# A change to a kernel

A Trainium2 kernel in raw Bass. Each change is traced through the code before it is run; then its result is given, and at the end why.

## The inputs

From the reference program:

~~~python
D_MODEL = 2048
BATCH = 1
SEQ = 512
DEPTH = 1
DEC_BATCH = 8
DEC_SEQ = 4
PAST_LEN = 4096
PAGE_SIZE = 128
S5_WIDTH = D_MODEL // 2
S5_GROUP = 16
S5_GROUPS = S5_WIDTH // S5_GROUP
S5_STATE = 64
DT_MIN = 1e-3
DT_MAX = 1e-1
POOL_WIDTH = D_MODEL // 2
POOL_WINDOWS = (2, 4, 8, 16)
POOL_GROUPS = len(POOL_WINDOWS)
POOL_GROUP_WIDTH = POOL_WIDTH // POOL_GROUPS
POOL_BUF = max(POOL_WINDOWS) - 1
IN_WIDTH = S5_WIDTH + POOL_WIDTH + 2 * D_MODEL
PEER_KEYS = 128
PEER_EXPERTS = PEER_KEYS * PEER_KEYS
PEER_HEADS = 8
PEER_QDIM = 256
PEER_HALF = PEER_QDIM // 2
PEER_TOPK = 16
PEER_BLOCK = 128
N_MOD = 6
EPS = 1e-6
kernel_name = "hybrid_s5_pool_peer_adaln_step"
~~~

The reference program's inputs, by name, type and shape:

~~~text
x_prompt: float32 [1, 512, 2048]
x_sample: float32 [8, 4, 2048]
state_s5_re: float32 [1, 8, 64, 64]
state_s5_im: float32 [1, 8, 64, 64]
state_pool: float32 [1, 8, 15, 1024]
c_prompt: float32 [1, 2048]
c_sample: float32 [8, 2048]
w_ada: float32 [1, 2048, 12288]
b_ada: float32 [1, 12288]
g_norm1: float32 [1, 2048]
g_norm2: float32 [1, 2048]
w_in: float32 [1, 2048, 6144]
s5_a_re: float32 [1, 64, 64]
s5_a_im: float32 [1, 64, 64]
s5_log_dt: float32 [1, 64]
s5_b_re: float32 [1, 64, 64, 16]
s5_b_im: float32 [1, 64, 64, 16]
s5_c_re: float32 [1, 64, 16, 64]
s5_c_im: float32 [1, 64, 16, 64]
s5_d: float32 [1, 1024]
w_glu: float32 [1, 1024, 1024]
b_glu: float32 [1, 1024]
w_pool: float32 [1, 4, 256, 256]
pool_scale: float32 [1, 1024]
w_proj_a: float32 [1, 1024, 2048]
w_proj_b: float32 [1, 1024, 2048]
w_out: float32 [1, 2048, 2048]
peer_wq: float32 [1, 2048, 2048]
peer_keys: float32 [1, 8, 2, 128, 128]
peer_u: float32 [1, 16384, 2048]
peer_v: float32 [1, 16384, 2048]
g_final: float32 [2048]
~~~

## The kernel

This version passes the check below. Parts that the changes do not touch are left out, as marked.

~~~python
import math
from contextlib import ExitStack
import numpy as np
import concourse.bass as bass
from concourse import mybir
F32 = mybir.dt.float32
U32 = mybir.dt.uint32
ALU = mybir.AluOpType
ACT = mybir.ActivationFunctionType
AX = mybir.AxisListType
P = 128
D = 2048
KD = D // P
T = 512
SEQS, STEPS = 8, 4
NS = SEQS * STEPS
TP = T // 2
NP = (TP + NS, TP)
# ... lines 19 to 21 left out
G, GC, ST = 64, 16, 64
L = 64
CHUNKS = TP // L
NB, NA = 4, 8
BUF = 15
# ... lines 27 to 30 left out
HEADS, TOPK = 8, 16
# ... lines 32 to 40 left out
SLAB = 2048
RING = 0
HT = RING + 4 * SLAB
MG = HT + KD * NP[0]
UA = MG + KD * NP[0]
UB = (UA + KW * NP[0], UA + KW * NP[1])
E = UA + 2 * KW * NP[0]
BB = E + 7168
CT = BB + 2048
US = CT + 2048
PH = US + 512
# ... lines 52 to 75 left out
WIDE1, WIDE2, WIDE_GT2 = MG, PH + 2048, E
KT, SEL = PH, PH + 2048
# ... lines 78 to 83 left out
REST_EX, REST_SUMS = H0 + 256, BT + 256
HID = (HT, E)
OWN_SUM = E + 4096
GATE_BUFS = BB
LATE_SUM = UA
# ... lines 89 to 96 stand in the diff
WEIGH = (128 + LEAD, 256 + LEAD, 288 + LEAD)
FIN_END = (288 + 131, 288 + 262)
STEPS_END = 288 + 262 + 32
SEMS = """consts_in c_in vec_in s5par_in h0_in c_zeroed c_weights_in b_weights_in x_in xb_in wpool_in pool_in
silu_done pair_full pair_free product_done acc_free ada_free staged h_ready y_done y_free act_step
dve_step dve_to_act act_to_dve mods_ready col_ready ua_ready ub_ready bb_ready s5_done y_ready z_ready
# ... lines 103 to 106 left out
class Count:
    def __init__(self, start=0):
        self.n = start
    def step(self, k=1):
        self.n += k
        return self.n
class Own:
    def __init__(self, eng, sem, start=0):
        self.eng, self.sem, self.count = eng, sem, Count(start)
    def did(self, instruction):
        instruction.then_inc(self.sem, 1)
        self.count.step()
# ... lines 119 to 123 left out
def bc(ap, axis, count):
    ap = ap.unsqueeze(axis)
    shape = list(ap.shape)
    shape[axis] = count
    return ap.to_broadcast(shape)
# ... lines 129 to 133 left out
V_OF = {v_at(g, d): (g, d) for g in range(GROUPS) for d in range(KD)}
# ... lines 135 to 160 left out
def layer(nc, i_, o_):
    with ExitStack() as ctx:
        A = ctx.enter_context(nc.sbuf_tensor("arena", [P, ARENA], F32))
        ps = ctx.enter_context(nc.psum_tensor("banks", [P, 4096], F32))
# ... lines 165 to 172 left out
        def V(off, n):
            return A[:, off:off + n]
        def V3(off, a, b):
            return V(off, a * b).rearrange("p (a b) -> p a b", a=a)
        def V4(off, a, b, c):
            return V(off, a * b * c).rearrange("p (a b c) -> p a b c", a=a, b=b)
# ... lines 179 to 183 left out
        mod = V3(MOD, MODS, C9)
        cT = V3(CS, KD, C9)
        ada_rows = V(AR, 128)
        ss, rstd = V(SS, 3), V(SS + 8, 3)
        bank = [ps[:, 512 * j:512 * j + 512] for j in range(8)]
        ACC, ADA, YBANK = (bank[0], bank[1]), bank[2], bank[7]
# ... lines 190 to 195 stand in the diff
        slab8 = [V3(RING + SLAB * j, 8, 256) for j in range(4)]
        hT, mT, uaT, ubT, ybT, yaT, outT = ([V3(off[p], k, NP[p]) for p in range(2)] for off, k in (
            ((HT, HT), KD), ((MG, MG), KD), ((UA, UA), KW), (UB, KW), (YB, KW), (YA, KW), (OUT, KD)))
        wpool = [V3(WPOOL[p], 8, 256) for p in range(2)]
        x1, xn = ([V3(off[p], TILES[p], D) for p in range(2)] for off in (X1, XN))
        tabc, tabs, coef = V4(E, NB, NA, L), V4(E + 2048, NB, NA, L), V4(E + 4096, NB, NA, L)
        coefS = V(E + 6144, 1024)
        BBT = (V3(BB, NA, 128), V3(BB + 1024, NA, 128))
        CTT = (V3(CT, NA, 128), V3(CT + 1024, NA, 128))
        ustage = V3(US, NA, L)
        W1, W2, W3, W4 = (V(PH + 512 * j, 512) for j in range(4))
        HB = [(V(PH + 2048 + 1024 * j, 512), V(PH + 2560 + 1024 * j, 512)) for j in range(2)]
        abr, abi, crr, cri, hlr, hli = (V(AB + 32 * j, 32) for j in range(6))
        h0 = (V(H0, 256), V(H0 + 256, 256))
# ... lines 210 to 212 left out
        c_wide = (V3(MG + 3328, NA, 128), V3(MG + 4352, NA, 128))
        b_nat = (V3(MG + 5376, 32, GC), V3(MG + 5888, 32, GC))
        b_wide = (V3(MG + 6400, 32, 32), V3(MG + 7424, 32, 32))
        out_prompt_rows, out_sample_rows = V(PH + 1024, 1024), V(PH + 1024, 1024)
        def piece(p, j):
            return V(PH + NP[p] * j, NP[p])
        def sig(p, j):
            return V(PH + NP[p] * (2 + j), NP[p])
# ... lines 221 to 242 left out
        def _(sp):
            def blocks(name):
                return i_[name].rearrange("(k p) n -> p k n", p=P)
            w_in, w_ada, w_out, w_q = (blocks(n) for n in ("w_in", "w_ada", "w_out", "peer_wq"))
# ... lines 247 to 249 left out
            def slab(src, products, user="product_done"):
# ... lines 251 to 254 left out
                dst = V(RING + SLAB * (n % 4), SLAB)
                if len(src.shape) == 3:
                    dst = dst.rearrange("p (a b) -> p a b", a=src.shape[1])
                sp.dma_start(dst, src).then_inc(ring_full[n % 4], 16)
                free_at.append((user, used[user].step(products)))
            def whole(w, m):
                slab(w[:, :, 128 * m:128 * m + 128], 1)
# ... lines 262 to 282 left out
            for name, rows in (("g_norm1", KD), ("g_norm2", KD), ("b_glu", KW), ("pool_scale", KW), ("s5_d", KW)):
                sp.dma_start(A[r:r + rows, vec_rows + 128:vec_rows + 256], i_[name].rearrange("(m q) -> m q", q=P)
                             ).then_inc(s["vec_in"], 16)
                r += rows
            for m in range(12):
                whole(w_ada, m)
            load_x(0)
            for m in range(12, GT1):
                whole(w_ada, m)
            used["product_done"].step()
            for p in range(2):
                if p == 0:
                    for m in range(KD):
                        whole(w_in, m)
                        whole(w_ada, GT1 + m)
                    sp.wait_ge(s["col_ready"], 2)
                    sp.dma_start(A[0:SEQS * BUF, POOLROWS:POOLROWS + W], i_["state_pool"].rearrange("s r c -> (s r) c")
# ... lines 300 to 302 left out
                else:
                    for m in range(KW):
                        whole(w_in, m)
                    for hd in range(HEADS):
                        whole(w_q, 2 * hd)
# ... lines 308 to 316 stand in the diff
                    sp.wait_ge(s["s5_done"], 2)
                    sp.dma_start(wpool[1], i_["w_pool"].rearrange("g (k p) n -> p (g k) n", p=P)
                                 ).then_inc(s["wpool_in"], 16)
                    sp.wait_ge(s["state_rows"], 2)
                    for k, name in enumerate(("new_s5_re_prompt", "new_s5_im_prompt")):
                        sp.dma_start(o_[name].rearrange("(i g) q -> i (g q)", g=2),
                                     A[0:32, PH + 128 * k:PH + 128 * k + 128]).then_inc(s["prompt_out"], 16)
                    sp.dma_start(o_["new_pool_prompt"], out_prompt_rows[0:BUF, :]).then_inc(s["prompt_out"], 16)
                used["product_done"].step(8)
                for m in range(8):
                    half(w_pb, m)
                    if p == 0:
                        whole(w_ada, SC2 + m)
                for i in range(8):
                    whole(w_in, KD + 2 * i)
                    if p == 0:
                        whole(w_ada, SC2 + 8 + i)
                    whole(w_in, KD + 2 * i + 1)
                    half(w_pa, i)
                for m in range(KD):
                    whole(w_out, m)
                    if p == 0:
                        whole(w_ada, GT2 + m)
# ... lines 340 to 377 left out
        def _(pool):
# ... lines 379 to 384 left out
            for k, name in enumerate(("state_s5_re", "state_s5_im")):
                rows = i_[name].rearrange("(u s) (i g) q -> u (s i) (g q)", u=2, g=2)
                for u in range(2):
                    dma(h0_rows[k][:, u, :], rows[u]).then_inc(s["h0_in"], 16)
            for k, name in enumerate(("s5_b_re", "s5_b_im")):
                dma(b_nat[k], i_[name].rearrange("(i g) q c -> (g q) i c", g=2)).then_inc(s["b_weights_in"], 16)
# ... lines 391 to 400 left out
            for k, name in enumerate(("new_s5_re_sample", "new_s5_im_sample")):
                rows = o_[name].rearrange("(u s) (i g) q -> u (s i) (g q)", u=2, g=2)
                for u in range(2):
                    dma(rows[u], V(PH + 256 + 256 * k + 128 * u, 128)).then_inc(s["state_out"], 16)
            for q in range(SEQS):
                dma(o_["new_pool_sample"][q, BUF - STEPS:BUF, :],
                    out_sample_rows[STEPS * q:STEPS * q + STEPS, :]).then_inc(s["state_out"], 16)
# ... lines 408 to 426 left out
            def rows_in(rows, src):
                r = free()
                dma(buf[r][0:rows, :], src).then_inc(buf_full[r], 16)
# ... lines 430 to 460 left out
        def _(pe):
            mm, flip = nc.tensor.matmul, nc.tensor.transpose
            pairs, slabs = Count(), Count()
            acc, ada_, h_in, yfree, stages = Count(), Count(), Count(), Count(), Count()
            pe.sem_inc(s["y_done"], 2)
            def turn(items):
                pe.wait_ge(s["pair_free"], pairs.step())
                for out, in_ in items:
                    last = flip(out, in_, ident[0:in_.shape[0], 0:in_.shape[0]])
                last.then_inc(s["pair_full"], 1)
            def pair():
                return PAIR[pairs.n % 2]
# ... lines 473 to 476 left out
            def product(weights, src, blocks):
                n = src.shape[2]
                out = ACC[acc.n % 2][:, 0:n]
                pe.wait_ge(s["acc_free"], acc.step())
                for k, (w, b) in enumerate(zip(weights, blocks)):
                    last = mm(out, w, src[:, b, :], start=k == 0, stop=k == len(blocks) - 1)
                last.then_inc(s["product_done"], 1)
            def main16(src):
                j = arrived()
                product([slab16[j][:, k, :] for k in range(16)], src, range(16))
# ... lines 487 to 490 left out
            def ada_turn():
                pe.wait_ge(s["ada_free"], ada_.step())
                return mm(ADA[:, 128:128 + C9], ada_rows, fold[:, 0:C9], start=True, stop=True)
            def ada():
                j = arrived()
                ada_turn()
                for k in range(KD):
                    q = k % 4
                    last = mm(ADA[32 * q:32 * q + C9, 0:128], cT[:, k, :], slab16[j][:, k, :],
                              start=k < 4, stop=k >= KD - 4)
                last.then_inc(s["product_done"], 1)
# ... lines 502 to 510 left out
            mm(ADA[:, 0:128], ada_rows, ada_rows, start=True, stop=True)
# ... lines 512 to 514 left out
            X, Z = pair()
# ... lines 516 to 518 left out
            X, Z = pair()
# ... lines 520 to 523 left out
            for k in range(2):
                X, Z = pair()
                turn([((X, Z)[a // 4][:, 128 * (a % 4):128 * (a % 4) + 128], c_wide[k][:, a, :]) for a in range(NA)])
            pe.wait_ge(s["bb_ready"], 1)
            for k in range(2):
                X, Z = pair()
                turn([((X, Z)[a // 4][:, 128 * (a % 4):128 * (a % 4) + 128],
                       b_wide[k][:, 4 * a:4 * a + 4, :].rearrange("p a b -> p (a b)")) for a in range(NA)])
            for m in range(12):
                ada()
            ada_turn().then_inc(s["product_done"], 1)
            def rows_to_columns(src, k):
                X, Z = pair()
                turn([(X[:, 128 * t:128 * t + 128], src[:, t, 128 * k:128 * k + 128]) for t in range(src.shape[1])])
            def columns_to_rows(src, k, wide=None):
# ... lines 539 to 581 stand in the diff
                    X, Z = pair()
                    turn([((X, Z)[k // 4][:, 128 * (k % 4):128 * (k % 4) + 128], slab16[j][:, 8 * half + k, :])
                          for k in range(8)])
            def gt2_turn(rows):
                pe.wait_ge(s["expand_ready"], 3)
                off = WIDE_GT2 + (0 if rows == 128 else 2048)
                for q in range(2):
                    X, Z = pair()
                    turn([((X, Z)[k // 4][0:rows, 128 * (k % 4):128 * (k % 4) + 128],
                           V(off + rows * (8 * q + k), rows)) for k in range(8)])
            def mixer(p):
# ... lines 593 to 607 left out
                for m in range(8):
                    main16(hT[p])
                    if p == 0:
                        ada()
                    main16(hT[p])
                    main8(yaT[p])
                pe.wait_ge(s["merged_ready"], p + 1)
                for m in range(KD):
                    main16(mT[p])
# ... lines 617 to 620 left out
                    if p == 1 and m in GT2_TURNS:
                        gt2_turn(128 if m == GT2_TURNS[0] else NS)
            def scores(hd, j, p, reads):
                X, Z = pair()
                pe.wait_ge(s["pair_free"], pairs.step())
                pe.wait_ge(s["acc_free"], reads + 2)
                for t in range(TILES[p]):
                    last = mm(X[:, 128 * t:128 * t + 128], qT[j][:, 128 * t:128 * t + 128],
                              V(KT + 128 * (2 * hd + j), 128), start=True, stop=True)
                last.then_inc(s["pair_full"], 1)
            pe.wait_ge(s["xn_ready"], 1)
            for k in range(KD):
                rows_to_columns(x1[0], k)
            pe.wait_ge(s["col_ready"], 2)
            for m in range(KD):
                main16(hT[0])
# ... lines 637 to 642 stand in the diff
            X, Z = pair()
            turn([((X, Z)[a // 4][0:NS, 128 * (a % 4):128 * (a % 4) + 128], ubT[0][:, a, TP:TP + NS])
                  for a in range(NA)])
            pe.wait_ge(s["pool_in"], 16)
            X, Z = pair()
            turn([((X, Z)[a // 4][:, 120 * (a % 4):120 * (a % 4) + 120],
                   A[0:SEQS * BUF, POOLROWS + 128 * a:POOLROWS + 128 * a + 128]) for a in range(NA)])
# ... lines 650 to 658 left out
            for m in range(3):
                main16(hT[1])
            pe.wait_ge(s["xn_ready"], 3)
            for k in range(KD):
                rows_to_columns(xn[0], k)
                if k % 4 == 3:
                    main16(hT[1])
            main16(hT[1])
            pe.wait_ge(s["expand_ready"], 2)
            for k in range(KD):
                columns_to_rows(mT[0], k, V3(WIDE2, KD, 128))
            pe.wait_ge(s["keys_laid"], 1)
            for hd in range(HEADS):
                main16(mT[0])
                main16(mT[0])
                scores(hd, 0, 0, acc.n - 1)
                main16(hT[1])
# ... lines 676 to 681 stand in the diff
            X, Z = pair()
            turn([((X, Z)[a // 4][0:BUF, 128 * (a % 4):128 * (a % 4) + 128], ubT[1][:, a, TP - BUF:TP])
                  for a in range(NA)])
            mixer(1)
            pe.wait_ge(s["out_ready"], 2)
            for k in range(KD):
# ... lines 688 to 701 left out
            def dense(m):
                j = arrived()
                free_bank(m)
                if m in U_OF:
                    rows = mT[1]
                else:
                    rows = hid[V_OF[m][0] % 2]
                for k in range(KD):
                    last = mm(dense_out(m), slab16[j][:, k, :], rows[:, k, :], start=k == 0, stop=k == KD - 1)
                last.then_inc(s["dense_done"], 1)
# ... lines 712 to 725 left out
            pe.wait_ge(s["pair_free"], pairs.n + 2)
            def one_hots(q):
# ... lines 728 to 730 left out
                for i in range(4):
                    last = mm(GATE[q % 4][:, 128 * i:128 * i + 128], hot[q % 2][0][:, i, :], hot[q % 2][1][:, i, :],
                              start=True, stop=True)
                last.then_inc(s["g_made"], 1)
# ... lines 735 to 752 left out
            for d in range(KD - 4, KD):
                pe.wait_ge(s["sum_read"], 7 * PER + d + 1)
                last = late_rows(d, 0, GATE)
            last.then_inc(s["rows_made"], 1)
            for d in range(KD):
                last = late_rows(d, 1, ROWS)
            last.then_inc(s["rows_made"], 1)
            pe.wait_ge(s["acc_ready"], 1)
            pe.wait_ge(s["fold_read"], 1)
            for n in range(4):
                last = mm(GATE[n][0:NS, :], fold, own_sum[:, 512 * n:512 * n + 512], start=True, stop=True)
            last.then_inc(s["rows_made"], 1)
        @block.scalar
        def _(act):
            fn = nc.scalar.activation
            products, acc, adas, pairs = Count(), Count(), Count(1), Count()
# ... lines 769 to 772 left out
            def accumulated(n):
                act.wait_ge(s["product_done"], products.step())
                return ACC[(acc.step() - 1) % 2][:, 0:n]
            def read(out, func, **kw):
                src = accumulated(out.shape[1])
                fn(out, src, func, **kw).then_inc(s["acc_free"], 1)
            def ada(m, rows=True):
                act.wait_ge(s["product_done"], products.step())
# ... lines 781 to 793 left out
            cr = A[0:C9, c_rows:c_rows + D]
            fn(cr, cr, ACT.Silu).then_inc(s["silu_done"], 1)
# ... lines 796 to 798 left out
            dt, lr, ph, phabs = (V(PH + 64 + 32 * j, 32) for j in range(4))
            act.wait_ge(s["dve_to_act"], from_dve.step())
            fn(dt, dt, ACT.Exp).then_inc(s["act_to_dve"], 1)
            act.wait_ge(s["dve_to_act"], from_dve.step())
# ... lines 803 to 808 left out
            def rooted():
                act.wait_ge(s["dve_to_act"], from_dve.step())
# ... lines 811 to 814 left out
            ada(GT1, rows=False)
            act.wait_ge(s["ada_free"], adas.n)
            act.sem_inc(s["mods_ready"], 1)
            for m in range(KW):
                read(uaT[0][:, m, :], ACT.Copy)
                ada(GT1 + m)
            done("ua_ready")
            fn(ustage, uaT[0][:, :, 0:L], ACT.Copy).then_inc(s["staged"], 1)
            for m in range(KW):
                read(ubT[0][:, m, :], ACT.Copy)
                ada(GT1 + KW + m)
            done("ub_ready")
# ... lines 827 to 837 stand in the diff
                                fn(ustage[:, :, 0:NS], uaT[0][:, :, TP:TP + NS], ACT.Copy).then_inc(s["staged"], 1)
            def piece_out(p, j):
                act.wait_ge(s["piece_done"], pieces.step())
                read(piece(p, j), ACT.Copy)
            def mixer(p):
# ... lines 843 to 845 left out
                for m in range(KW):
                    read(yaT[p][:, m, :], ACT.Sigmoid, bias=bgluT[:, m:m + 1])
                done("glu_ready")
                for m in range(KW):
                    read(ybT[p][:, m, :], ACT.Copy, scale=pscaleT[:, m:m + 1])
# ... lines 851 to 856 left out
                for i in range(8):
                    if i > 1:
                        act.wait_ge(s["piece_done"], pieces.n)
                    read(sig(p, 2 * (i % 2)), ACT.Sigmoid)
                    if p == 0:
                        ada(SC2 + 8 + i)
                    read(sig(p, 2 * (i % 2) + 1), ACT.Sigmoid)
# ... lines 864 to 887 left out
            def query(j, p, before):
                act.wait_ge(s["pair_full"], before)
# ... lines 890 to 904 left out
            fn(ustage, uaT[1][:, :, 0:L], ACT.Copy).then_inc(s["staged"], 1)
# ... lines 906 to 918 left out
            act.dma_start(gt2_rows[1][0:NS], gt2S[0:NS]).then_inc(s["gt2_saved"], 16)
# ... lines 920 to 979 left out
            last = STEPS_END
# ... lines 981 to 987 left out
        def _(dve):
# ... lines 989 to 992 left out
            pf = Own(dve, s["pair_free"], 2)
            full, acc = Count(), Count(2)
            dve.sem_inc(s["pair_free"], 2)
# ... lines 996 to 998 left out
            def take():
                X, Z = PAIR[full.n % 2]
                dve.wait_ge(s["pair_full"], full.step())
                return X, Z
# ... lines 1003 to 1008 left out
            def act_back():
                dve.wait_ge(s["act_to_dve"], from_act.step())
# ... lines 1011 to 1019 left out
            def add(a, k):
# ... lines 1021 to 1023 left out
                else:
                    dve.wait_ge(s["buf_used"], last_add.n)
                    v.scalar_tensor_tensor(out=own_sum, in0=row, scalar=wts[a][:, k:k + 1], in1=own_sum,
                                           op0=ALU.mult, op1=ALU.add).then_inc(s["buf_used"], 1)
# ... lines 1028 to 1036 left out
            def weigh(a):
# ... lines 1038 to 1040 left out
                ex, w3 = (x[:, 0:n].rearrange("p (h k) -> p h k", k=TOPK) for x in (expo, wts[a]))
# ... lines 1042 to 1073 left out
            def own_tokens():
# ... lines 1075 to 1082 left out
                for a in range(3):
                    for k in range(128 if a < 2 else 32):
                        add(a, k)
# ... lines 1086 to 1099 left out
            X, _ = take()
            pf.did(cp(V(CS, KD * C9), X[:, 0:KD * C9]))
            signal("col_ready")
            X, Z = take()
            did(cp(V(BT, MODS), X[:, 0:MODS]))
            pf.did(cp(vecs, Z[:, 0:56]))
            signal("mods_ready")
            dve.wait_ge(s["s5par_in"], 48)
            did(cp(A[0:32, par_rows + 256:par_rows + 384].rearrange("p (g q) -> p g q", g=2),
                   bc(A[0:32, par_rows + 384:par_rows + 386], 2, ST)))
            signal("rows_laid")
# ... lines 1111 to 1125 stand in the diff
            then(tt(t1, aim, dt, ALU.mult))
            then(ts(q, t1, 1.0 / (2.0 * math.pi), None, ALU.mult))
            then(ts(q, q, ROUND, None, ALU.add))
            then(ts(q, q, -ROUND, None, ALU.add))
            for part in TWO_PI:
                then(v.scalar_tensor_tensor(out=t1, in0=q, scalar=-part, in1=t1, op0=ALU.mult, op1=ALU.add))
# ... lines 1132 to 1141 left out
            then(tt(den, t1, t2, ALU.add))
            did(v.reciprocal(den, den))
            did(ts(q, abr, -1.0, None, ALU.add))
# ... lines 1145 to 1148 left out
            did(tt(t4, q, aim, ALU.mult))
            settle()
            did(tt(fre, t1, t2, ALU.add))
            did(tt(fim, t3, t4, ALU.subtract))
            settle()
            did(tt(fre, fre, den, ALU.mult))
# ... lines 1155 to 1177 stand in the diff
                X, Z = take()
                did(ts(V(CT + 1024 * k, 512), X, (1.0, -1.0)[k], None, ALU.mult))
                pf.did(ts(V(CT + 1024 * k + 512, 512), Z, (1.0, -1.0)[k], None, ALU.mult))
            for k in range(2):
                X, Z = take()
                did(cp(V(BB + 1024 * k, 512), X))
                pf.did(cp(V(BB + 1024 * k + 512, 512), Z))
# ... lines 1185 to 1188 left out
            def normalise(src, dst):
                n = src.shape[1]
                then(ts(ss[:, 0:n], ss[:, 0:n], 1.0 / D, EPS, ALU.mult, ALU.add))
# ... lines 1192 to 1194 left out
                for t in range(n):
                    did(ts(dst[:, t, :], src[:, t, :], rstd[:, t:t + 1], None, ALU.mult))
                signal("xn_ready")
            def modulate(dst, p, sc, sh):
                for k in range(KD):
                    X, Z = take()
                    done = did if p == 0 else pf.did
                    done(ts(dst[:, k, 0:TP], X[:, 0:TP], mod[:, sc + k, 0:1], mod[:, sh + k, 0:1], ALU.mult, ALU.add))
                    if p == 0:
                        pf.did(cp(dst[:, k, TP:], X[:, TP:TP + NS]))
# ... lines 1205 to 1233 left out
            while n < L:
                w1, w2 = V3(PH + 1024, 32, n), V3(PH + 2048, 32, n)
# ... lines 1236 to 1238 left out
                did(tt(tc[:, :, n:2 * n], w1, w2, ALU.subtract))
                settle()
                did(tt(w1, tc[:, :, 0:n], pi, ALU.mult))
                then(tt(w2, tsn[:, :, 0:n], pr, ALU.mult))
                did(tt(tsn[:, :, n:2 * n], w1, w2, ALU.add))
# ... lines 1244 to 1247 left out
                did(tt(pw[0], pw[2], pw[3], ALU.subtract))
# ... lines 1249 to 1251 left out
            did(cp(V3(E + 4096, 32, L), bc(lr, 2, L)))
            did(cp(V3(E + 6144, 32, NS), bc(lr, 2, NS)))
            did(v.memset(V(HL, 64), 0.0))
            settle()
            did(v.memset(V3(E + 4096, 32, L)[:, :, 0:1], 0.0))
            did(v.memset(V3(E + 6144, 32 * SEQS, STEPS)[:, :, 0:1], 0.0))
            settle()
            ydone, ylast, yout = Count(), Count(2), Count(1)
            def carry(hr, hi, cr, ci, w, br, bi):
                did(tt(w[0], br, hr, ALU.mult))
                did(tt(w[1], bi, hi, ALU.mult))
                did(tt(w[2], br, hi, ALU.mult))
                did(tt(w[3], bi, hr, ALU.mult))
                settle()
# ... lines 1266 to 1280 stand in the diff
                did(tt(w3, w3, w4, ALU.subtract))
                settle()
                did(tt(first(w1), first(w1), cr, ALU.add))
                did(tt(first(w3), first(w3), ci, ALU.add))
                settle()
                did(v.tensor_tensor_scan(w2, cf, w1, 0.0, ALU.mult, ALU.add))
                did(v.tensor_tensor_scan(w4, cf, w3, 0.0, ALU.mult, ALU.add))
                settle()
                dve.wait_ge(s["y_done"], ydone.step())
                did(tt(view(w1), view(w2), cos, ALU.mult))
                did(tt(view(w3), view(w4), sin, ALU.mult))
                did(tt(view(hi), view(w4), cos, ALU.mult))
                settle()
                did(tt(hr, w1, w3, ALU.subtract))
                did(tt(view(w4), view(w2), sin, ALU.mult))
                settle()
                did(tt(hi, hi, w4, ALU.add))
                settle()
                did(cp(save[0], save[2](hr)))
                did(cp(save[1], save[2](hi)))
                dve.sem_inc(s["h_ready"], 1)
                settle()
            def outputs(chunk_columns, n):
                did(tt(W1[:, 0:NA * n].rearrange("p (a n) -> p a n", a=NA), chunk_columns, bc(dT, 2, n), ALU.mult))
                settle()
                dve.wait_ge(s["y_done"], ylast.step(4))
                tt(chunk_columns, W1[:, 0:NA * n].rearrange("p (a n) -> p a n", a=NA),
                   YBANK[:, 0:NA * n].rearrange("p (a n) -> p a n", a=NA), ALU.add).then_inc(s["y_free"], 1)
                dve.wait_ge(s["y_free"], yout.step())
            def chunks(p):
                for c in range(CHUNKS):
# ... lines 1312 to 1318 stand in the diff
                             (hlr[:, col], hli[:, col],
                              lambda w: w.rearrange("p (a t) -> p a t", a=NA)[:, :, L - 1]))
                        if b == 0 and c > 0:
                            outputs(uaT[p][:, :, L * c - L:L * c], L)
                        if p == 1 and b % 2:
                            steps(AFTER_HEADS + 2 * c + b // 2 + 1)
            dve.wait_ge(s["ua_ready"], 1)
            chunks(0)
            abrS, abiS = bc(abr, 2, SEQS), bc(abi, 2, SEQS)
            def by_state(w):
                return w.rearrange("p (i q) -> p i q", q=SEQS)
            cS = (V(PH + 1280, 256), V(PH + 1792, 256))
            carry(by_state(h0[0]), by_state(h0[1]), by_state(cS[0]), by_state(cS[1]),
# ... lines 1332 to 1338 stand in the diff
                     (h0[0][:, col], h0[1][:, col],
                      lambda w: w.rearrange("p (i t) -> p i t", t=STEPS)[:, :, STEPS - 1]))
                if b == 0:
                    outputs(uaT[0][:, :, TP - L:TP], L)
            outputs(uaT[0][:, :, TP:], NS)
            dve.wait_ge(s["y_free"], yout.n)
# ... lines 1345 to 1353 stand in the diff
            X, Z = take()
            did(cp(out_sample_rows[0:NS, 0:512], X[0:NS, :]))
            pf.did(cp(out_sample_rows[0:NS, 512:1024], Z[0:NS, :]))
            signal("state_rows")
            def prompt_pool(p):
                PA, PB = V3(PH + 2048, 2, TP + BUF), V3(PH + 2048 + 2 * (TP + BUF), 2, TP + BUF)
# ... lines 1360 to 1362 left out
                for g, win in enumerate(WINDOWS):
# ... lines 1364 to 1367 left out
                    src, dst = PA, PB
                    for lev in range(g + 1):
                        lo, sh = 2 ** (lev + 1) - 1, 2 ** lev
                        then(tt(dst[:, :, lo:], src[:, :, lo:], src[:, :, lo - sh:TP + BUF - sh], ALU.add))
                        src, dst = dst, src
                    if p == 0:
                        then(tt(src[:, :, BUF:BUF + 16], src[:, :, BUF:BUF + 16], bc(corr[:, g, :], 1, 2), ALU.mult))
                    then(v.scalar_tensor_tensor(out=u, in0=src[:, :, BUF:], scalar=1.0 / win, in1=u,
                                                op0=ALU.mult, op1=ALU.subtract))
            prompt_pool(0)
            dve.wait_ge(s["state_out"], 16 * 13)
            EX = V(PH, 1216).rearrange("p (a q e) -> p a q e", a=KW, q=SEQS)
            EB = [V(PH + 1216 + 304 * j, 304).rearrange("p (a q e) -> p a q e", a=2, q=SEQS) for j in range(2)]
            X, Z = take()
            for k, src in enumerate((X, Z)):
                last = cp(EX[:, 4 * k:4 * k + 4, :, 0:BUF],
# ... lines 1384 to 1389 left out
            for g, win in enumerate(WINDOWS):
                src, dst = EX[:, 2 * g:2 * g + 2], EB[0]
                for lev in range(g + 1):
                    lo, sh = 2 ** (lev + 1) - 1, 2 ** lev
                    then(tt(dst[:, :, :, lo:], src[:, :, :, lo:], src[:, :, :, lo - sh:19 - sh], ALU.add))
                    src, dst = dst, EB[(lev + 1) % 2]
# ... lines 1396 to 1402 left out
            def mixer(p):
# ... lines 1404 to 1408 left out
                def gated(m, j, gate=None):
                    dst, src = mT[p][:, m, :], piece(p, j)
                    dve.wait_ge(s["acc_free"], acc.step())
                    if gate is not None:
                        then(tt(src, src, gate, ALU.mult))
                    tt(dst, dst, src, ALU.add if gate is not None else ALU.mult).then_inc(s["piece_done"], 1)
# ... lines 1415 to 1485 left out
            def head(hd, p):
# ... lines 1487 to 1496 left out
                for half in range(2):
# ... lines 1498 to 1500 left out
                    dve.sem_inc(s["pair_free"], 1)
                    pf.count.step()
                col = slice(TOPK * hd, TOPK * hd + TOPK)
# ... lines 1504 to 1524 left out
                for k in range(2):
                    then(tt(flat_match, bc(low[:, n * k:n * k + n], 2, 16), bc(iota16, 1, n), ALU.is_equal))
                    then(tt(match, match, bc(tif[:, :, k, :], 2, 16), ALU.mult))
                    then(v.tensor_reduce(place[k], match, AX.X, ALU.add))
                if p == 1:
                    for k in range(2):
                        did(cp(V4(PLB, 2, 2, 128)[:, k, :, col], place[k]))
                    settle()
                else:
                    then(v.scalar_tensor_tensor(out=V3(IDX, 3, 128).bitcast(U32)[:, :, col], in0=place[0],
                                                scalar=128.0, in1=place[1], op0=ALU.mult, op1=ALU.add))
                    dve.sem_inc(s["head_ready"], 1)
            for hd in range(HEADS - 1):
                head(hd, 0)
                steps(2 * hd)
            head(HEADS - 1, 0)
            for r in range(4):
                p4 = slice(32 * r, 32 * r + 32)
                did(cp(ixS[p4], ids[2][p4, 32 * r:32 * r + 32]))
                did(cp(gS[p4], best[0][p4, 2, 32 * r:32 * r + 32]))
            signal("head_ready")
            steps(AFTER_HEADS)
            dve.wait_ge(s["ua_ready"], 2)
            chunks(1)
            outputs(uaT[1][:, :, TP - L:TP], L)
            dve.wait_ge(s["y_free"], yout.n)
# ... lines 1551 to 1558 stand in the diff
            X, Z = take()
            did(cp(out_prompt_rows[0:BUF, 0:512], X[0:BUF, :]))
            pf.did(cp(out_prompt_rows[0:BUF, 512:1024], Z[0:BUF, :]))
            signal("state_rows")
            prompt_pool(1)
            dve.wait_ge(s["prompt_out"], 16 * 3)
# ... lines 1565 to 1568 left out
            did(cp(V(WIDE_GT2, D).rearrange("p (k n) -> p k n", k=KD), bc(mod[:, GT2:GT2 + KD, 0], 2, 128)))
            for q in range(SEQS):
                did(cp(V3(WIDE_GT2 + D, KD, NS)[:, :, STEPS * q:STEPS * q + STEPS],
                       bc(mod[:, GT2:GT2 + KD, 1 + q], 2, STEPS)))
# ... lines 1573 to 1575 left out
            for dst, rows, upto in ((gt2P, 128, AFTER_ZA + 18), (gt2S, NS, AFTER_ZA + 28)):
                steps(upto)
                for q in range(2):
                    X, Z = take()
                    did(cp(dst[0:rows, 1024 * q:1024 * q + 512], X[0:rows, :]))
                    pf.did(cp(dst[0:rows, 1024 * q + 512:1024 * q + 1024], Z[0:rows, :]))
# ... lines 1582 to 1628 left out
            def total(m):
# ... lines 1630 to 1634 left out
                else:
                    dve.wait_ge(s["sum_read"], KD * (g - 1) + d + 1)
                    v.scalar_tensor_tensor(out=late_sum[d], in0=dense_out(m), scalar=gain, in1=late_sum[d],
                                           op0=ALU.mult, op1=ALU.add).then_inc(s["sum_read"], 1)
# ... lines 1639 to 1716 left out
    return tuple(r[name].reshape(shape) for name, shape in zip(OUTPUTS, RETURNED))
~~~

## The check

Each version is built for the chip and then run in the instruction-level simulator with its race detector on. The run must end, and the outputs must be finite and agree with the reference within bounds. A version can fail by a data race, a semaphore race, a deadlock, NaN or inf, wrong values, a read of memory that it has not written, or a refusal by the build. The simulator fills memory that was never written with NaN and refuses most reads of bytes that still belong to an earlier tile.

## Change 1, to the kernel above

~~~diff
--- before.py
+++ after.py
@@ -89,8 +89,8 @@
 HOT, SLOT_ROWS = PH, PH + 2048
 BUFFER = (GA + 3 * D, GA + 4 * D, GA + 5 * D, PH, PH + D)
 S5_PAIR = 8 + KD
-PAIRS_A = S5_PAIR + NB * (CHUNKS + 1) + 3 + 4 * KD + 2
-PAIRS_WQ = (PAIRS_A, PAIRS_A + 2 * HEADS + NB * CHUNKS + 2 + KD + 2 + 4 + KD)
+PAIRS_A = S5_PAIR + 2 * (CHUNKS + 1) + 3 + 4 * KD + 2
+PAIRS_WQ = (PAIRS_A, PAIRS_A + 2 * HEADS + 2 * CHUNKS + 2 + KD + 2 + 4 + KD)
 KEYS_TURN, GT2_TURNS = (7, 4), (8, 12)
 LEAD = 24
 U_END = (128, 256, 288)
@@ -190,6 +190,9 @@
         PAIR = ((bank[3], bank[4]), (bank[5], bank[6]))
         GATE = [bank[j] for j in (3, 4, 5, 6)]
         ROWS = [bank[j] for j in (0, 1, 2, 7)]
+        def states(unit, n):
+            rows = ps[:, 512 * 3:512 * 7].rearrange("p (b w) -> p b w", b=NB)
+            return [rows[:, :, 4 * n * k + 2 * n * (unit % 2):4 * n * k + 2 * n * (unit % 2) + 2 * n] for k in range(2)]
         def dense_out(m):
             return bank[dense_bank(m)][:, 0:TP]
         slab16 = [V3(RING + SLAB * j, 16, 128) for j in range(4)]
@@ -308,9 +311,9 @@
                         whole(w_q, 2 * hd + 1)
                         whole(w_in, KW + hd)
                 for m in range(KD):
-                    whole(w_in, 2 * KD + m)
                     if p == 0:
                         whole(w_ada, SH2 + m)
+                    whole(w_in, 2 * KD + m)
                 for m in range(4):
                     half(w_glu, m)
                 if p == 1:
@@ -539,43 +542,53 @@
                 X, Z = pair()
                 turn([(X[:, 128 * t:128 * t + 128], src[:, k, 128 * t:128 * t + 128]) for t in range(2)]
                      + ([(X[:, 256:384], wide[:, k, :])] if wide is not None else []))
-            def s5_in(b, n):
-                X, Z = pair()
-                pe.wait_ge(s["pair_free"], pairs.step())
-                for k, out in enumerate((X, Z)):
-                    for a in range(NA):
-                        last = mm(out[:, n * a:n * a + n], BBT[k][32 * b:32 * b + 32, a, :],
-                                  ustage[32 * b:32 * b + 32, a, 0:n], start=True, stop=True)
+            def s5_in(unit, n):
+                pe.wait_ge(s["pair_free"], pairs.n + 2)
+                pairs.step()
+                for u in (unit, unit + 1):
+                    for j in range(2):
+                        for k, out in enumerate(states(u, n)):
+                            for b in range(NB):
+                                rows = slice(32 * b, 32 * b + 32)
+                                last = mm(out[:, b, n * j:n * j + n], BBT[k][rows, 2 * u + j, :],
+                                          ustage[rows, 2 * u + j, 0:n], start=True, stop=True)
                 last.then_inc(s["pair_full"], 1)
-            def s5_out(b, n):
+            def s5_out(unit, n):
                 pe.wait_ge(s["h_ready"], h_in.step())
-                if b == 0:
+                if unit == 0:
                     pe.wait_ge(s["y_free"], yfree.step())
-                hr, hi = HB[b % 2]
-                for a in range(NA):
-                    out = YBANK[32 * b:32 * b + 32, n * a:n * a + n]
-                    mm(out, CTT[0][:, a, 32 * b:32 * b + 32], hr[:, n * a:n * a + n], start=True, stop=False)
-                    last = mm(out, CTT[1][:, a, 32 * b:32 * b + 32], hi[:, n * a:n * a + n], start=False, stop=True)
+                for j in range(2):
+                    a = 2 * unit + j
+                    for k, h in enumerate(HB[unit % 2]):
+                        for b in range(NB):
+                            rows, col = slice(32 * b, 32 * b + 32), n * (NB * j + b)
+                            last = mm(YBANK[rows, n * a:n * a + n], CTT[k][:, a, rows], h[:, col:col + n],
+                                      start=k == 0, stop=k == 1)
                 last.then_inc(s["y_done"], 1)
             def s5(p):
+                def next_in(c, unit):
+                    if unit == 1:
+                        s5_in(2, L)
+                    elif unit == 3 and (c < CHUNKS - 1 or p == 0):
+                        pe.wait_ge(s["staged"], stages.step())
+                        s5_in(0, L if c < CHUNKS - 1 else NS)
                 pe.wait_ge(s["staged"], stages.step())
                 s5_in(0, L)
                 for c in range(CHUNKS):
-                    for b in range(NB):
-                        if b < NB - 1:
-                            s5_in(b + 1, L)
-                        elif c < CHUNKS - 1 or p == 0:
-                            pe.wait_ge(s["staged"], stages.step())
-                            s5_in(0, L if c < CHUNKS - 1 else NS)
-                        main16(hT[p])
+                    for unit in range(NB):
                         if p == 0:
                             ada()
-                        s5_out(b, L)
+                            next_in(c, unit)
+                            main16(hT[p])
+                        else:
+                            main16(hT[p])
+                            next_in(c, unit)
+                        s5_out(unit, L)
                 if p == 0:
-                    for b in range(NB):
-                        if b < NB - 1:
-                            s5_in(b + 1, NS)
-                        s5_out(b, NS)
+                    for unit in range(NB):
+                        if unit == 1:
+                            s5_in(2, NS)
+                        s5_out(unit, NS)
             def keys_turn():
                 j = arrived()
                 for half in range(2):
@@ -637,6 +650,7 @@
                 ada()
             s5(0)
             pe.wait_ge(s["rows_laid"], 2)
+            pe.wait_ge(s["pair_free"], pairs.n + 2)
             X, Z = pair()
             turn([(X[:, 128 * k:128 * k + 128], V(PH + 3136 + 128 * k, 128)) for k in range(4)])
             pe.wait_ge(s["ub_ready"], 1)
@@ -676,6 +690,7 @@
                 scores(hd, 1, 0, acc.n - 1)
             s5(1)
             pe.wait_ge(s["rows_laid"], 3)
+            pe.wait_ge(s["pair_free"], pairs.n + 2)
             X, Z = pair()
             turn([(X[0:32, 128 * k:128 * k + 128], V(PH + 3072 + 32 * k, 32)) for k in range(2)])
             pe.wait_ge(s["ub_ready"], 2)
@@ -827,11 +842,11 @@
             def s5(p):
                 for c in range(CHUNKS):
                     for b in range(NB):
-                        read(mT[p][:, NB * c + b, :], ACT.Sigmoid)
                         if p == 0:
                             ada(SH2 + NB * c + b)
+                        read(mT[p][:, NB * c + b, :], ACT.Sigmoid)
                         if b == 2:
-                            act.wait_ge(s["pair_full"], pairs.step(4))
+                            act.wait_ge(s["pair_full"], pairs.step(2))
                             if c < CHUNKS - 1:
                                 fn(ustage, uaT[p][:, :, L * c + L:L * c + 2 * L], ACT.Copy).then_inc(s["staged"], 1)
                             elif p == 0:
@@ -1111,15 +1126,11 @@
             X, _ = take()
             are, aim, dt, lr, ph, phabs, q, t1, t2, t3, t4, fre, fim, den = (V(PH + 32 * j, 32) for j in range(14))
             for k, dst in enumerate((are, aim, dt)):
-                last = cp(dst.rearrange("p (b a) -> p b a", b=NB),
-                          X[:, 32 * k:32 * k + 32].rearrange("p (a b) -> p b a", b=NB))
-                (did if k < 2 else pf.did)(last)
+                (did if k < 2 else pf.did)(cp(dst, X[:, 32 * k:32 * k + 32]))
             X, Z = take()
             for k, (src, dst) in enumerate(((X, h0[0]), (Z, h0[1]))):
-                for b in range(NB):
-                    last = cp(dst[:, 64 * b:64 * b + 64].rearrange("p (a q) -> p q a", a=NA),
-                              src[:, 0:256].rearrange("p (q a b) -> p b q a", q=SEQS, a=NA)[:, b])
-                    (pf.did if k == 1 and b == 3 else did)(last)
+                last = cp(dst.rearrange("p (i q) -> p q i", q=SEQS), src[:, 0:256].rearrange("p (q i) -> p q i", q=SEQS))
+                (pf.did if k == 1 else did)(last)
             to_act()
             act_back()
             did(tt(lr, are, dt, ALU.mult))
@@ -1155,23 +1166,17 @@
             did(tt(fim, fim, den, ALU.mult))
             settle()
             dve.wait_ge(s["b_weights_in"], 32)
-            byba = "p (a b) c -> p b a c"
             for k in range(2):
                 m1, m2 = V(PH + 512, 512), V(PH + 1024, 512)
                 for g in range(2):
                     r = slice(64 * g, 64 * g + 64)
-                    for b in range(NB):
-                        for f, src, dst in ((fre, b_nat[k], m1), (fim, b_nat[1 - k], m2)):
-                            did(tt(dst[r, 128 * b:128 * b + 128].rearrange("p (a c) -> p a c", a=NA),
-                                   src[r].rearrange(byba, b=NB)[:, b], bc(f[r, 8 * b:8 * b + 8], 2, GC), ALU.mult))
+                    for f, src, dst in ((fre, b_nat[k], m1), (fim, b_nat[1 - k], m2)):
+                        did(tt(dst[r].rearrange("p (i c) -> p i c", c=GC), src[r], bc(f[r], 2, GC), ALU.mult))
                 settle()
                 for g in range(2):
                     r = slice(64 * g, 64 * g + 64)
-                    for b in range(NB):
-                        did(tt(b_wide[k][r].rearrange(byba, b=NB)[:, b, :, 16 * g:16 * g + 16],
-                               m1[r, 128 * b:128 * b + 128].rearrange("p (a c) -> p a c", a=NA),
-                               m2[r, 128 * b:128 * b + 128].rearrange("p (a c) -> p a c", a=NA),
-                               ALU.subtract if k == 0 else ALU.add))
+                    did(tt(b_wide[k][r, :, 16 * g:16 * g + 16], m1[r].rearrange("p (i c) -> p i c", c=GC),
+                           m2[r].rearrange("p (i c) -> p i c", c=GC), ALU.subtract if k == 0 else ALU.add))
                 settle()
             signal("bb_ready")
             for k in range(2):
@@ -1266,15 +1271,17 @@
                 did(tt(cr, w[0], w[1], ALU.subtract))
                 did(tt(ci, w[2], w[3], ALU.add))
                 settle()
-            def unit(b, sz, view, cos, sin, cf, cr, ci, first, save):
-                X, Z = take()
-                br, bi = X[:, 0:sz], Z[:, 0:sz]
+            def unit(b, sz, parts, view, cos, sin, cf, cr, ci, first, save):
+                re, im = (x.rearrange("p b (j w) -> p j b w", j=2) for x in states(b, sz // 8))
+                if b % 2 == 0:
+                    take()
                 w1, w2, w3, w4 = (w[:, 0:sz] for w in (W1, W2, W3, W4))
                 hr, hi = (w[:, 0:sz] for w in HB[b % 2])
-                did(tt(view(w1), view(br), cos, ALU.mult))
-                did(tt(view(w2), view(bi), sin, ALU.mult))
-                did(tt(view(w3), view(bi), cos, ALU.mult))
-                pf.did(tt(view(w4), view(br), sin, ALU.mult))
+                for j, (of, state, c, sn) in enumerate(parts):
+                    did(tt(of(w1), state(re), c, ALU.mult))
+                    did(tt(of(w2), state(im), sn, ALU.mult))
+                    did(tt(of(w3), state(im), c, ALU.mult))
+                    (pf.did if b % 2 and j == len(parts) - 1 else did)(tt(of(w4), state(re), sn, ALU.mult))
                 settle()
                 pf.settle()
                 did(tt(w1, w1, w2, ALU.add))
@@ -1312,7 +1319,9 @@
                     carry(hlr, hli, crr, cri, [V(PH + 32 * j, 32) for j in range(4)], abr, abi)
                     for b in range(NB):
                         col = slice(8 * b, 8 * b + 8)
-                        unit(b, 512, lambda w: w, tabc[:, b].rearrange("p a t -> p (a t)"),
+                        unit(b, 512, [(lambda w: w.rearrange("p (j b t) -> p j b t", j=2, b=NB), lambda x: x)
+                                      + tuple(tab[:, b].rearrange("p (j b) t -> p j b t", j=2) for tab in (tabc, tabs))],
+                             lambda w: w, tabc[:, b].rearrange("p a t -> p (a t)"),
                              tabs[:, b].rearrange("p a t -> p (a t)"), coef[:, b].rearrange("p a t -> p (a t)"),
                              crr[:, col], cri[:, col],
                              lambda w: w.rearrange("p (a t) -> p a t", a=NA)[:, :, 0],
@@ -1332,7 +1341,11 @@
                   [by_state(V(PH + 256 * j, 256)) for j in range(4)], abrS, abiS)
             for b in range(NB):
                 col = slice(64 * b, 64 * b + 64)
-                unit(b, 256, lambda w: w.rearrange("p (a q t) -> p a q t", a=NA, q=SEQS),
+                parts = [(lambda w, j=j: w[:, 128 * j:128 * j + 128].rearrange("p (b q t) -> p b q t", b=NB, q=SEQS),
+                          lambda x, j=j: x[:, j].rearrange("p b (q t) -> p b q t", q=SEQS))
+                         + tuple(bc(tab[:, b, NB * j:NB * j + NB, 0:STEPS], 2, SEQS) for tab in (tabc, tabs))
+                         for j in range(2)]
+                unit(b, 256, parts, lambda w: w.rearrange("p (a q t) -> p a q t", a=NA, q=SEQS),
                      bc(tabc[:, b, :, 0:STEPS], 2, SEQS), bc(tabs[:, b, :, 0:STEPS], 2, SEQS),
                      coefS[:, 256 * b:256 * b + 256], cS[0][:, col], cS[1][:, col],
                      lambda w: w.rearrange("p (i t) -> p i t", t=STEPS)[:, :, 0],
@@ -1345,9 +1358,8 @@
             dve.sem_inc(s["y_ready"], 1)
             signal("s5_done")
             for k in range(2):
-                for b in range(NB):
-                    did(cp(V(PH + 3136 + 256 * k, 256).rearrange("p (q a b) -> p b a q", q=SEQS, a=NA)[:, b],
-                           h0[k][:, 64 * b:64 * b + 64].rearrange("p (a q) -> p a q", a=NA)))
+                did(cp(V(PH + 3136 + 256 * k, 256).rearrange("p (q i) -> p i q", q=SEQS),
+                       h0[k].rearrange("p (i q) -> p i q", q=SEQS)))
             signal("rows_laid")
             X, Z = take()
             pf.did(cp(V(PH + 256, 512), X))
@@ -1551,8 +1563,7 @@
             dve.sem_inc(s["y_ready"], 1)
             signal("s5_done")
             for k, src in enumerate((hlr, hli)):
-                did(cp(V(PH + 3072 + 32 * k, 32).rearrange("p (a b) -> p b a", b=NB),
-                       src.rearrange("p (b a) -> p b a", b=NB)))
+                did(cp(V(PH + 3072 + 32 * k, 32), src))
             signal("rows_laid")
             X, Z = take()
             pf.did(cp(A[0:32, PH:PH + 256], X[0:32, 0:256]))
~~~

### Trace

1. The diff, hunk by hunk.
 - `PAIRS_A`, `PAIRS_WQ`: the S5 pair terms become `2 * (CHUNKS + 1)` and `2 * CHUNKS`.
 - `states`: new views over PSUM banks 3 to 6.
 - SP: in the S5 block `w_ada` slabs now precede `w_in` slabs for p = 0.
 - PE `s5_in`, `s5_out`, `s5`: a unit becomes two `a` by four `b`; pairs, `pair_full`, `staged`, `h_ready`, `y_free` and bank 7 are touched.
 - PE: an extra `pair_free` wait before the turn that follows each `s5`.
 - ACT: `ada` before `read`; `pairs.step(2)`.
 - DVE: parameters, h0, B scaling and state rows in natural index order; `unit` takes `parts`; sample `parts`.

2. PSUM geometry. With n = 64, `4 * n * k + 2 * n * (unit % 2)` gives starts 0, 128 (k = 0) and 256, 384 (k = 1), each 128 wide, ending at 512. With n = 32 the last start is 192 and the end 256. Each matmul writes `out[:, b, n*j:n*j+n]`, at most 64 columns in bank 3 + b. Do different row tiles share a bank? `rows = slice(32 * b, 32 * b + 32)` selects the row tile and b also selects the bank, so row tile 0 goes only to bank 3, and row tile 3 only to bank 6. The Trainium skill's PSUM page warns of colliding row tiles in one bank; this layout keeps them apart. Each is `start=True, stop=True`, so clearing bits over the bank costs no other group a sum.

3. One s5_in covers four banks, not two. Can PE overwrite a bank still being read? `pair_free` starts at 2. At index n, the wait `pairs.n + 2` asks for 2 + n, meaning all n earlier pairs are freed. For s5(0), n = 24, and all eight setup turns plus 16 modulate turns must be freed. For `s5_in(2)`, n = 25, so unit 1's reads must be over. The freeing increment is `pf.did if b % 2 and j == len(parts) - 1`, on the final read of the odd unit; VectorE is strict FIFO, and unit 0's reads were settled before unit 1 began.

4. The turn after `s5` is the opposite hazard: its own wait covers only the pair two back. The new `pe.wait_ge(s["pair_free"], pairs.n + 2)` stands before both such turns. The following turn waits for the s5 pair as its "two back" anyway. Between s5_ins, PE runs only `ada` (bank 2), `main16` (banks 0, 1) and `s5_out` (bank 7).

5. Counts. p = 0: initial 1, then units 1 and 3 of four chunks give 8, then `s5_in(2, NS)` gives 1: total 10 = 2 * (4 + 1). DVE takes at b = 0 and 2: 2 * 4 + 2 = 10. p = 1: 1 + 4 + 3 = 8, DVE 8. Both constants agree, and the parity of later `PAIR[full.n % 2]` stays equal on both sides.

6. ACT overwrite of `ustage`. At b == 2 of chunk 0 the wait is base + 2; with a base of 24 that is 26, the completion of `s5_in(2, L)`, which holds units 2 and 3. Chunk 3 asks for 32, the eighth pair. So all reads of the old stage are finished. The line that sets the base for p = 1 is left out.

7. Can the stricter waits make a cycle? p = 0, chunk 0: PE at unit 1 waits for DVE unit 1's reads. DVE unit 0 waits `y_done` ≥ 1 and unit 1 reads before its own wait of 2; the initial value is 2. Hence `s5_in(2)` goes. At unit 3, PE waits `staged`, which ACT gives after the unit 2 product; PE issued that earlier. It also waits for DVE unit 3's reads, which need unit 2 finished, so `y_done` ≥ 3, met by `s5_out(0)`. DVE chunk 1 unit 0 waits 5, i.e. three outs; `outputs` then waits 6, all four. PE's `s5_out(3)` needs only h_ready 4. Next `s5_out(0)` needs `y_free`, from `outputs`, itself before unit 1. A middle chunk shifts the `y_done` and `h_ready` counts by 4. The sample pass: `s5_in(0, NS)` at chunk 3 unit 3, `s5_in(2, NS)` at unit 1, the same chain. p = 1 merely issues `main16` first, and skips staging at the end on both PE and ACT. No cycle appears.

8. Product order. SP loads ada, w_in; PE runs `ada()`, then `main16`; ACT runs `ada(...)`, then `read`. All 16 trips pair up. At the seam ACT's last `ada(GT1 + KW + 7)` is followed directly by `ada(SH2)`. Back-to-back adas are guarded by `pe.wait_ge(s["ada_free"], ada_.step())`. The slab ring counts one product each, in the same sequence.

9. `s5_out`: for one j, k = 0 starts quadrants b = 0..3 at column n*a, then k = 1 accumulates there. Does a start of another b clear the first sum? Zero regions are per bank and quadrant, and the b outputs lie in separate quadrants; a later j starts only after the earlier group stopped. Different column tiles may use one bank at once, per the skill's PSUM page. The last unit has a = 6, 7, ending at 512.

10. Index order, where wrong values would come from. Natural i = 4a + b. Unit u, part j, b: i = 8u + 4j + b, matching `col = slice(8 * b, 8 * b + 8)` and tables `tab[:, b]`. `h` column `n * (NB * j + b)` matches "p (j b t)". B: `b_wide[:, 4a:4a+4, :]` is turned so that partition 32b holds i = 4a + b; m1, m2, fre and b_nat are now all natural. ustage rows 32b in block a are the same channels. C uses `CTT[k][:, a, rows]`, unchanged in meaning. The first-order names (`are`, `aim`, `dt`) are copied plainly, so abr, lr, tables and coef follow. h0 is (i q), and a unit's 64 columns are 8 i by 8 q; `coefS` is (i q t). Outputs: h0 goes to (q i), hlr straight. Every permutation removed on input is removed on output.

11. Shapes and legality. Chunk: out, PSUM and table are [128, 2, 4, 64]; sample: each [128, 4, 8, 4], with re[:, j] width 32 split q = 8, t = 4, and j = 0, 1 filling w columns 0..255. Three free dims already occur in the sample `view`. Only one operand of each `tt` is in PSUM, and the skill allows reading several banks in one instruction. The h0 copy is [128, 8, 32] on both sides. B slices use partitions 64g for inputs alike, so no quadrant mismatch between inputs.

12. HB reuse: `view(hi)` is first written after the `y_done` wait, which means the out of two units earlier is complete. W buffers remain settled by `settle()`. `pf.settle()` on an even unit asks for a count already reached.

13. Weighing: no fault found. The riskiest new access is PE writing all four banks 3 to 6 in one pair, closed by `pe.wait_ge(s["pair_free"], pairs.n + 2)` before each s5_in and before each turn that follows. What remains is ACT's unseen pair base for p = 1. The forecast is a pass.

Verdict before the run: it passes the check (chance of passing: 88 in 100).

### Result

The version passed the check. It also gave the right result on a Trainium2 chip.

## Why change 1 passed

A near version failed with a data race:

~~~text
PsumBankConflict: PSUM bank conflict (core 0): DVE READ(banks) and the earlier PE WRITE(banks) both use PSUM bank 3, partitions 0-31, and nothing orders them: the earlier instruction is PE instruction #1204 and engine DVE is only synchronized with PE instructions through #1192.
Prior Instruction I-4976 :  PE Matmult out=[dt.float32@banks_set+1856:[[4096, 128], [1, 64]]] in=[dt.float32@arena_set+33472:[[53202, 32], [1, 64]], dt.float32@arena_set+29568:[[53202, 32], [1, 128]]] start_tensor_calc=True stop_tensor_calc=True tile_size=(32, 128) tile_position=(0, 0) 
[cut]
~~~

From that version to this one (the hunks that bear on the fault; 4 others are left out):

~~~diff
--- before.py
+++ after.py
@@ -191,8 +191,7 @@
         GATE = [bank[j] for j in (3, 4, 5, 6)]
         ROWS = [bank[j] for j in (0, 1, 2, 7)]
-        def states(n, size):
-            off = 256 * (n % 2)
-            return [ps[:, 512 * 3:512 * 7].rearrange("p (b w) -> p b w", b=NB)[:, :, off + 2 * size * k:off + 2 * size * (k + 1)]
-                    for k in range(2)]
+        def states(unit, n):
+            rows = ps[:, 512 * 3:512 * 7].rearrange("p (b w) -> p b w", b=NB)
+            return [rows[:, :, 4 * n * k + 2 * n * (unit % 2):4 * n * k + 2 * n * (unit % 2) + 2 * n] for k in range(2)]
         def dense_out(m):
             return bank[dense_bank(m)][:, 0:TP]
@@ -545,14 +544,14 @@
                      + ([(X[:, 256:384], wide[:, k, :])] if wide is not None else []))
             def s5_in(unit, n):
-                out = states(pairs.n, n)
-                pe.wait_ge(s["pair_free"], pairs.step())
-                for j in range(2):
-                    for k in range(2):
-                        for b in range(NB):
-                            rows = slice(32 * b, 32 * b + 32)
-                            last = mm(out[k][:, b, n * j:n * j + n], BBT[k][rows, 2 * unit + j, :],
-                                      ustage[rows, 2 * unit + j, 0:n], start=True, stop=True)
-                            if j == k == 1:
-                                last.then_inc(s["pair_full"], 1)
+                pe.wait_ge(s["pair_free"], pairs.n + 2)
+                pairs.step()
+                for u in (unit, unit + 1):
+                    for j in range(2):
+                        for k, out in enumerate(states(u, n)):
+                            for b in range(NB):
+                                rows = slice(32 * b, 32 * b + 32)
+                                last = mm(out[:, b, n * j:n * j + n], BBT[k][rows, 2 * u + j, :],
+                                          ustage[rows, 2 * u + j, 0:n], start=True, stop=True)
+                last.then_inc(s["pair_full"], 1)
             def s5_out(unit, n):
                 pe.wait_ge(s["h_ready"], h_in.step())
@@ -1270,6 +1273,7 @@
                 settle()
             def unit(b, sz, parts, view, cos, sin, cf, cr, ci, first, save):
-                re, im = (x.rearrange("p b (j w) -> p j b w", j=2) for x in states(full.n, sz // 8))
-                take()
+                re, im = (x.rearrange("p b (j w) -> p j b w", j=2) for x in states(b, sz // 8))
+                if b % 2 == 0:
+                    take()
                 w1, w2, w3, w4 = (w[:, 0:sz] for w in (W1, W2, W3, W4))
                 hr, hi = (w[:, 0:sz] for w in HB[b % 2])
@@ -1278,5 +1282,5 @@
                     did(tt(of(w2), state(im), sn, ALU.mult))
                     did(tt(of(w3), state(im), c, ALU.mult))
-                    (pf.did if j == len(parts) - 1 else did)(tt(of(w4), state(re), sn, ALU.mult))
+                    (pf.did if b % 2 and j == len(parts) - 1 else did)(tt(of(w4), state(re), sn, ALU.mult))
                 settle()
                 pf.settle()
~~~

The rule, from the Trainium skill's PSUM page and the message, is that two engines must be ordered by bank and quadrant, even on disjoint columns. The kernel before the change gave each unit two banks of its own through `PAIR`, alternating. Now `states` lays both units of a pair across banks 3 to 6, so their disjoint columns protect nothing.

Order comes from both ends. PE's `pe.wait_ge(s["pair_free"], pairs.n + 2)` demands that every earlier pair is freed, and the freeing increment (`pf.did if b % 2 and j == len(parts) - 1`) comes only with the odd unit's last read. DVE's `take()` on even `b` waits for one `pair_full`, raised after the second unit's last matmul.

The near version gave each unit a 256-column half of all four banks and waited only `pairs.step()`, two units back. The message's column 1856 is bank 3, offset 320: the odd half, `j` = 1, `k` = 0. PE's write of that unit was therefore unordered against a DVE read of the same bank, likely of the even half. That version also raised `pair_full` inside the `b` loop, four times a unit against one counted by `take()`, which released DVE early; one increment alone would still leave the halves unordered (not run).

The trace in hindsight. The forecast was right. Step 3 decided it, with the `pairs.n + 2` wait and the freeing on the odd unit. Recounted: 10 and 8 S5 pairs, the wait of 27 before the first `s5_in(2, L)`, and `y_done` values 3, 5 and 6 all hold. Step 6 took ACT's base of 24 without its printed line and left the base for p = 1 open; step 12 relied on the unprinted body of `settle()`. The simulator pass and the right chip result show no failure from either. Step 3 asked only about PE overwriting; the whole-pair `take()`, which keeps DVE out until PE has finished the second unit, was not spelled out.

To carry over. When a PSUM layout moves two units from separate banks into column halves of shared banks, check that the consumer's wait covers all writes to those banks and that the next writes wait for all its reads. Count the semaphore increments per unit as well, by the loop in which they stand.
